# A change to a kernel

A Trainium2 kernel in raw Bass. Each change is traced through the code before it is run; then its result is given, and at the end why.

## The inputs

From the reference program:

~~~python
D_MODEL = 1024
BATCH = 1
SEQ = 256
DEPTH = 2
N_HEADS = 16
HEAD_DIM = D_MODEL // N_HEADS
Q_CHUNK = 64
NEG_INF = -1e30
LN_EPS = 1e-5
MOBA_BLOCK = 256
MOBA_TOPK = 3
NSA_KV_HEADS = 4
NSA_GROUP = N_HEADS // NSA_KV_HEADS
CMP_LEN = 32
CMP_STRIDE = 16
CMP_HIDDEN = 256
SLC_BLOCK = 64
SLC_TOPN = 16
SLC_LOCAL = 2
WINDOW = 512
REL_BUCKETS = 32
REL_MAX_DIST = 128
N_EXPERTS = 32
N_GROUPS = 8
EXPERTS_PER_GROUP = N_EXPERTS // N_GROUPS
TOP_K = 2
D_EXPERT = 512
MOE_BLOCK = 128
N_MOBA_LAYERS = (DEPTH + 1) // 2
N_NSA_LAYERS = DEPTH // 2
DEEPNORM_ALPHA = (2 * DEPTH) ** 0.25
DEEPNORM_BETA = (8 * DEPTH) ** -0.25
kernel_name = 'moba_nsa_deepnorm_grouped_moe'
_drawn_inputs = setup_inputs
def setup_inputs(seed: int = 0) -> dict:
    key = jax.random.key(seed)
    ks = jax.random.split(key, 20)
    nrm = lambda k, shape, s: jax.random.normal(k, shape, jnp.float32) * s
    HD = N_HEADS * HEAD_DIM
    d_in_nsa = HD + 6 * NSA_KV_HEADS * HEAD_DIM + 3 * N_HEADS
    return dict(
        x=nrm(ks[0], (BATCH, SEQ, D_MODEL), 1.0),
        rel_bias=nrm(ks[1], (REL_BUCKETS, N_HEADS), 0.5),
        router_w=nrm(ks[2], (D_MODEL, N_EXPERTS), D_MODEL ** -0.5),
        router_b=nrm(ks[3], (N_EXPERTS,), 0.01),
        ln_g=1.0 + nrm(ks[4], (DEPTH, 2, D_MODEL), 0.05),
        ln_b=nrm(ks[5], (DEPTH, 2, D_MODEL), 0.05),
        moba_w_in=nrm(ks[6], (N_MOBA_LAYERS, D_MODEL, 3 * HD), D_MODEL ** -0.5),
        moba_w_out=nrm(ks[7], (N_MOBA_LAYERS, HD, D_MODEL), DEEPNORM_BETA * HD ** -0.5),
        nsa_w_in=nrm(ks[8], (N_NSA_LAYERS, D_MODEL, d_in_nsa), D_MODEL ** -0.5),
        nsa_w_out=nrm(ks[9], (N_NSA_LAYERS, HD, D_MODEL), DEEPNORM_BETA * HD ** -0.5),
        nsa_pos_k=nrm(ks[10], (N_NSA_LAYERS, CMP_LEN, HEAD_DIM), 0.1),
        nsa_pos_v=nrm(ks[11], (N_NSA_LAYERS, CMP_LEN, HEAD_DIM), 0.1),
        nsa_ck_w1=nrm(ks[12], (N_NSA_LAYERS, CMP_LEN * HEAD_DIM, CMP_HIDDEN), (CMP_LEN * HEAD_DIM) ** -0.5),
        nsa_ck_w2=nrm(ks[13], (N_NSA_LAYERS, CMP_HIDDEN, HEAD_DIM), CMP_HIDDEN ** -0.5),
        nsa_cv_w1=nrm(ks[14], (N_NSA_LAYERS, CMP_LEN * HEAD_DIM, CMP_HIDDEN), (CMP_LEN * HEAD_DIM) ** -0.5),
        nsa_cv_w2=nrm(ks[15], (N_NSA_LAYERS, CMP_HIDDEN, HEAD_DIM), CMP_HIDDEN ** -0.5),
        moe_w_gate=nrm(ks[16], (DEPTH, N_EXPERTS, D_MODEL, D_EXPERT), D_MODEL ** -0.5),
        moe_w_up=nrm(ks[17], (DEPTH, N_EXPERTS, D_MODEL, D_EXPERT), D_MODEL ** -0.5),
        moe_w_down=nrm(ks[18], (DEPTH, N_EXPERTS, D_EXPERT, D_MODEL), DEEPNORM_BETA * D_EXPERT ** -0.5),
    )
def setup_inputs(seed=0):
    import zlib
    import numpy as np
    out = dict(_drawn_inputs(seed))
    spreads = {}
    factors = {'nsa_pos_k': 25.074, 'nsa_pos_v': 2.732}
    for name, (base, spread) in spreads.items():
        noise = np.random.default_rng([zlib.crc32(name.encode()), seed]).standard_normal(out[name].shape)
        drawn = base * np.exp(spread * noise) if base else spread * noise
        out[name] = __import__('jax').numpy.asarray(drawn.astype(out[name].dtype))
    for name, factor in factors.items():
        out[name] = (out[name] * factor).astype(out[name].dtype)
    return out
~~~

## The kernel

This version passes the check below. Parts that the changes do not touch are left out, as marked.

~~~python
from contextlib import ExitStack
import numpy as np
import concourse.bass as bass
from concourse import mybir
F32 = mybir.dt.float32
I32 = mybir.dt.int32
ALU = mybir.AluOpType
ACT = mybir.ActivationFunctionType
AX = mybir.AxisListType.X
P = 128
D = 1024
SEQ = 256
NT = SEQ // P
KT = D // P
HEADS, DH = 16, 64
KV = 4
GROUP = HEADS // KV
LAYERS = 2
# ... lines 19 to 22 left out
E, EG, NG = 32, 4, 8
# ... lines 24 to 26 left out
PAIRS = E // 2
SPARE_PAIR = 8
ALPHA = (2 * LAYERS) ** 0.25
EPS = 1e-5
# ... lines 31 to 42 left out
def shape_tables():
    p = np.arange(P)
    cols = {}
    cols["ident"] = np.eye(P)
# ... lines 47 to 50 left out
    cols["first32"] = np.tile(E - np.arange(E), (P, 1))
# ... lines 52 to 69 left out
def build(nc, x_in, rel_bias, router_w, router_b, ln_g, ln_b, moba_w_in, moba_w_out, nsa_w_in, nsa_w_out,
# ... lines 71 to 73 left out
    with ctx:
# ... lines 75 to 78 left out
        def sem2(name):
            return [sem(f"{name}_{l}") for l in range(LAYERS)]
# ... lines 81 to 85 left out
        xT = sb("xT", [P, KT, SEQ])
        work = sb("work", [P, 4 * 2048])
        tab = sb("tab", [P, place["bucket"][0]])
        softmax_area = sb("softmax_area", [P, SLOT])
        probs = softmax_area[:, 0:18 * P].rearrange("p (j k) -> p j k", k=3 * P)
        probsT = softmax_area[:, 18 * P:30 * P].rearrange("p (j k) -> p j k", k=3 * P)
        rel_w = sb("rel_w", [BUCKETS + 1, HEADS])
        router = sb("router", [P, (KT - 1) * E + P])
        gate_w = sb("gate_w", [P, (KT - 1) * 3 * HEADS + P])
        router_bias = sb("router_bias", [P, E])
# ... lines 96 to 107 left out
        job_scale = sb("job_scale", [P, 3, 2, NT])
        stats = sb("stats", [P, NT, 12])
        moments = sb("moments", [P, NT, 2])
        rstd = sb("rstd", [P, NT])
        one = sb("one", [P, 8, NT])
        slot_of = sb("slot_of", [P, NT, E])
        chosen = sb("chosen", [P, NT, E])
        weight = sb("weight", [P, NT, E])
        crowded = sb("crowded", [P, 1])
        crowded_i = sb("crowded_i", [P, 1], I32)
        bank = [ctx.enter_context(nc.psum_tensor(f"bank{i}", [P, 512], F32)) for i in range(8)]
# ... lines 119 to 121 left out
        def table(name, n=P):
            a, b = place[name]
            return tab[0:n, a:b]
        ident = table("ident")
# ... lines 126 to 136 left out
        cmp_pT = xT[:, 0:4, :]
# ... lines 138 to 147 left out
        route = work[:, 4864:5376].rearrange("p (k t e) -> p k t e", t=NT, e=E)
# ... lines 149 to 157 left out
        first_use = [0, len(moba_uses) + 3 * E]
        first_moe = [len(moba_uses), len(moba_uses) + 3 * E + len(nsa_uses)]
        USES_PER_PAIR = 6
        spare_roles = [(4, 5), (3, 4, 5)]
        spared = [first_moe[l] + SPARE_PAIR * USES_PER_PAIR + j for l in range(LAYERS) for j in spare_roles[l]]
        def loads_through(u):
            return 16 * (u // NSLOT + 1 - sum(v < u and v % NSLOT == u % NSLOT for v in spared))
        def spare_weights(j):
            if j == 5:
                halves = [x.rearrange("p a b -> p (a b)").rearrange("p (t n) -> p t n", t=2) for x in (oT, xT)]
# ... lines 168 to 191 left out
        max_ready, exp_ready, scale_ready, probs_dve, probs_pool = (
            sem2("max_ready"), sem2("exp_ready"), sem2("scale_ready"), sem2("probs_dve"), sem2("probs_pool"))
# ... lines 194 to 196 left out
        var_ready, std_ready, normed_tiles = sem("var_ready"), sem("std_ready"), sem("normed_tiles")
# ... lines 198 to 215 left out
        spread_ready, acc_added, acc_started = sem2("spread_ready"), sem2("acc_added"), sem2("acc_started")
# ... lines 217 to 219 left out
        ov_silu, ov_chain = sem2("ov_silu"), sem2("ov_chain")
        stored = sem("stored")
        freed = {}
        for l, uses in enumerate((moba_uses, nsa_uses)):
# ... lines 224 to 231 left out
        PAIR_USES = [("gate", 0), ("gate", 1), ("up", 0), ("up", 1), ("down", 0), ("down", 1)]
        def pair_freed(l, j, i):
            kind, _ = PAIR_USES[j]
# ... lines 235 to 256 left out
        def _(sp):
            def load_fixed(l, uses):
                for n, src in enumerate(uses):
# ... lines 260 to 290 left out
            def load_spares_late(l):
                src = weights_of(l, "down", 2 * SPARE_PAIR + 1)
                for half, (dst, sem_, n) in enumerate(((oT, mix_ready[l], 8), (xT, logits_ready[l], 1))):
# ... lines 294 to 297 left out
            sp.dma_start(tab[:, :], tables[:, 0:place["bucket"][0]]).then_inc(tables_loaded, 16)
            sp.dma_start(bucket_rows, tables[0:BUCKETS + 1, place["bucket"][0]:place["bucket"][1]]).then_inc(tables_loaded, 16)
            for l, uses in enumerate((moba_uses, nsa_uses)):
# ... lines 301 to 315 left out
                with sp.Fori(SPARE_PAIR + 2, PAIRS) as i:
# ... lines 317 to 320 left out
                with sp.If(flag > 0):
                    for j in range(USES_PER_PAIR):
                        sp.wait_ge(*pair_freed(l, j, PAIRS - 1))
                    with sp.Fori(0, E) as e:
                        sp.wait_ge(ov_pe[l], e * OV_PE + 1)
                        for s, kind in enumerate(("gate", "up", "down")):
                            sp.dma_start(slot_for(kind, s), weights_of(l, kind, e)).then_inc(ov_loaded[s][l], 16)
                    sp.wait_ge(ov_pe[l], E * OV_PE + 1)
# ... lines 329 to 335 left out
        def _(pool):
# ... lines 337 to 339 left out
            nc.gpsimd.memset(router[:, KT * E:], 0.0).then_inc(pads_ready, 1)
            nc.gpsimd.memset(gate_w[:, KT * 3 * HEADS:], 0.0).then_inc(pads_ready, 1)
            pool.dma_start(router[:, 0:KT * E].rearrange("p (t n) -> p t n", t=KT),
                           router_w.rearrange("(p t) n -> p t n", t=KT)).then_inc(small_loaded, 16)
            pool.dma_start(router_bias[:, :], bass.AP(tensor=router_b.tensor, offset=0, ap=[[0, P], [1, E]])).then_inc(small_loaded, 16)
            for b, src in enumerate((nsa_pos_k, nsa_pos_v)):
                pool.dma_start(pos_rows[:, b, :], src[0].rearrange("(l o) d -> l (o d)", o=2)).then_inc(small_loaded, 16)
            for b, src in enumerate((nsa_ck_w2, nsa_cv_w2)):
                pool.dma_start(cmp_w2[:, b, :, :], src[0].rearrange("(f p) d -> p f d", p=P)).then_inc(small_loaded, 16)
            pool.wait_ge(dist_copied, 1)
            pool.dma_start(dist_dram.ap(), dist_row).then_inc(dist_stored, 16)
            pool.wait_ge(dist_stored, 16)
            pool.dma_start(bias[:, :, :], bass.AP(tensor=dist_dram.ap().tensor, offset=0, ap=[[1, P], [BIAS_W, HEADS], [1, SEQ]])).then_inc(bias_loaded, 16)
            pool.dma_start(gate_w[:, 0:KT * 3 * HEADS].rearrange("p (t n) -> p t n", t=KT),
                           nsa_w_in[0][:, 2560:2608].rearrange("(p t) n -> p t n", t=KT)).then_inc(small_loaded, 16)
            def load_norm(k):
                if k:
                    pool.wait_ge(normed_tiles, NT * k)
                for w, src in enumerate((ln_g, ln_b)):
                    pool.dma_start(norm_w[:, w, :], bass.AP(tensor=src.tensor, offset=k * D, ap=[[0, P], [1, D]])).then_inc(norm_loaded, 16)
# ... lines 360 to 369 stand in the diff
                    nc.gpsimd.memset(cmp_in[:, :, :, KV * N_CMP:], 0.0).then_inc(pads_ready, 1)
                scale_probs(l)
                load_norm(2 * l + 1)
                if l + 1 < LAYERS:
                    load_norm(2 * l + 2)
        @block.tensor
        def _(pe):
            mm, tr = nc.tensor.matmul, nc.tensor.transpose
            def arrived(u):
                pe.wait_ge(loaded[slot_no(u)], loads_through(u))
            def transpose_x(n, tt):
                after(pe, xT_copied, 2 * (NT * n + tt))
                for half in range(2):
                    for t in range(4):
                        last = tr(bank[4 + half][:, t * P:(t + 1) * P], xs[:, tt, 4 * half + t::KT], ident)
                    last.then_inc(xT_ready, 1)
            def xT_here(n, tt):
                pe.wait_ge(xT_copied, 2 * (NT * n + tt + 1))
            def normed(l, n, tt):
                k = norm_tiles(l, n, tt)
# ... lines 390 to 392 left out
            def project_T(l, g, w, lhs_cols):
                proj_bank_free(l, g)
                for n, pick_cols in enumerate(lhs_cols):
                    for t in range(KT):
                        last = mm(bank[g % 2][:, n * SEQ:(n + 1) * SEQ], pick_cols(w, t), xT[:, t, :],
                                  start=(t == 0), stop=(t == KT - 1))
                return last
            def project_tok(l, g, w, tt, width=512):
                proj_bank_free(l, g)
                for t in range(KT):
                    last = mm(bank[g % 2][:, 0:width], xT[:, t, tt * P:(tt + 1) * P], w[:, t, 0:width],
# ... lines 404 to 407 left out
            def attention(l, job, compressed):
                n_steps = len(job_pairs[l])
                for s in range(n_steps + 3):
                    if s < n_steps:
# ... lines 412 to 414 left out
                        for a in range(2):
                            mm(bank[2 + a][:, 0:P], both[a]["q"][:, 0:P], both[a]["k"][:, 0:P], start=True, stop=True)
                        for a in range(2):
                            last = mm(bank[2 + a][:, P:3 * P], both[a]["q"][:, P:SEQ], both[a]["k"], start=True, stop=True)
# ... lines 419 to 424 left out
                    if 0 <= s - 2 < n_steps:
                        j = s - 2
                        pe.wait_ge(probs_dve[l], j + 1)
                        pe.wait_ge(probs_pool[l], j + 1)
                        after(pe, probsT_dve[l], j)
                        after(pe, probsT_act[l], j)
                        for a in range(2):
                            for b in range(3):
                                last = tr(bank[4 + a][:, b * P:(b + 1) * P], probs[:, 2 * (j % 3) + a, b * P:(b + 1) * P], ident)
                        last.then_inc(probsT_ready[l], 1)
                    if 0 <= s - 3:
# ... lines 436 to 441 left out
                        if br == 0:
                            after(pe, o_copied[l], m - 1)
                        ps = [bank[6 + m % 2][DH * a:DH * a + DH, :] for a in range(2)]
                        pt = [probsT[:, 2 * (j % 2) + a, :] for a in range(2)]
                        for a in range(2):
                            mm(ps[a][:, 0:SEQ], both[a]["v"](0), pt[a][:, 0:SEQ], start=br == 0, stop=False)
                        for a in range(2):
                            last = mm(ps[a][:, P:SEQ], both[a]["v"](1), pt[a][:, SEQ:3 * P], start=False, stop=final and not compressed)
                        if final and compressed:
                            for a in range(2):
                                last = compressed(2 * m + a, ps[a][:, 0:SEQ])
                        last.then_inc(pv_done[l], 1)
            def out_piece(l, k):
                c, tt, n = k // 4, k // 2 % 2, k % 2
                if k % 4 == 0:
                    arrived(first_moe[l] - 2 + c)
                    pe.wait_ge(o_copied[l], 4 * (c + 1))
                after(pe, mix_added[l], k - 1)
                w = slot4(first_moe[l] - 2 + c)
                for t in range(4):
# ... lines 462 to 467 stand in the diff
                    transpose_x(2 * l + 1, tt)
                    if tt == 0:
                        pe.wait_ge(small_loaded, SMALL_LOADS)
                        pe.wait_ge(pads_ready, 2)
                    xT_here(2 * l + 1, tt)
                    for t in range(KT):
# ... lines 474 to 485 stand in the diff
                for half in range(2):
                    after(pe, acc_added[l], 4 * (i - 2) + 2 + half)
                    for t in range(4):
                        for tt in range(NT):
                            last = mm(bank[half][:, t * P:(t + 1) * P], xs[:, tt, 4 * half + t::KT],
                                      pick[:, tt, :, :].rearrange("p e s -> p (e s)"), start=(tt == 0), stop=(tt == 1))
                    last.then_inc(gathered[l], 1)
            def gate_up(l, i, weights):
                pe.wait_ge(xg_dve[l], i + 1)
                pe.wait_ge(xg_act[l], i + 1)
                for k, done, read in ((0, gate_done, silu_ready), (1, up_done, hid_ready)):
                    after(pe, read[l], i)
                    w = [weights(2 * k + e) for e in range(2)]
                    for t in range(KT):
                        for e in range(2):
                            last = mm(bank[2 + k][e * CAP:(e + 1) * CAP, :], xgT[:, t, e * CAP:(e + 1) * CAP],
                                      w[e](t, 0, FF), start=(t == 0), stop=(t == KT - 1))
                    last.then_inc(done[l], 1)
            def transpose_hidden(l, i):
                pe.wait_ge(hid_ready[l], i + 1)
                after(pe, acc_added[l], 4 * (i - 1) + 1)
                for m in range(FT):
                    last = tr(bank[4][:, m * P:(m + 1) * P], hid[:, m * P:(m + 1) * P], ident)
                last.then_inc(hidT_psum[l], 1)
            def weights_by_slot(l, i):
                pe.wait_ge(pickw_ready[l], i + 1)
                after(pe, acc_added[l], 4 * i)
                for tt in range(NT):
                    last = tr(bank[7][:, tt * P:(tt + 1) * P], pick_w[:, tt, :, :].rearrange("p e s -> p (e s)"), ident)
                last.then_inc(pickwT_psum[l], 1)
            def down(l, i, weights):
                pe.wait_ge(hidT_ready[l], i + 1)
                w = [weights(4 + e) for e in range(2)]
                for n in range(2):
                    for m in range(FT):
                        for e in range(2):
                            last = mm(bank[5 + n][e * CAP:(e + 1) * CAP, :], hidT[:, m, e * CAP:(e + 1) * CAP],
                                      w[e](m, n * 512, (n + 1) * 512), start=(m == 0), stop=(m == FT - 1))
                    last.then_inc(down_done[l], 1)
            def spread(l, i):
# ... lines 526 to 528 left out
                for k, b in enumerate(SPREAD_BANKS):
                    tt, n = divmod(k, 2)
                    mm(bank[b][:, :], pick_wT[:, tt, :], y_slot[:, n * 512:(n + 1) * 512], start=True, stop=True).then_inc(spread_ready[l], 1)
            def experts(l):
# ... lines 533 to 555 left out
                with pe.Fori(SPARE_PAIR + 1, PAIRS - 1) as i:
                    pair(i, since=SPARE_PAIR + 1)
                pair(PAIRS - 1, last=True)
                spread(l, PAIRS - 1)
            def overflow(l):
                pe.wait_ge(flag_ready[l], 1)
                flag = pe.value_load(crowded_i[0:1, 0:1], min_val=0, max_val=1)
                with pe.If(flag > 0):
                    pe.wait_ge(acc_added[l], 4 * PAIRS)
                    tr(bank[6][:, 0:P], ident, ident).then_inc(ov_pe[l], 1)
                    with pe.Fori(0, E) as e:
                        for s in range(3):
                            pe.wait_ge(ov_loaded[s][l], 16 * e + 16)
                        for r in range(2):
# ... lines 570 to 572 left out
                            for half in range(2):
                                for t in range(4):
                                    for tt in range(NT):
                                        mm(bank[half][:, t * P:(t + 1) * P], xs[:, tt, 4 * half + t::KT],
                                           pick[:, tt, :, :].rearrange("p e s -> p (e s)"), start=(tt == 0), stop=(tt == 1))
                            for tt in range(NT):
                                last = tr(bank[2][:, tt * P:(tt + 1) * P], pick_w[:, tt, :, :].rearrange("p e s -> p (e s)"), ident)
# ... lines 580 to 582 left out
                            for k in range(2):
                                w = ring[:, k, :].rearrange("p (t n) -> p t n", t=KT)
                                for mt in range(FT):
                                    for t in range(KT):
                                        last = mm(bank[2 + k][:, mt * P:(mt + 1) * P], w[:, t, mt * P:(mt + 1) * P], xgT[:, t, :],
# ... lines 588 to 592 left out
                            for c in range(KT):
                                for mt in range(FT):
                                    last = mm(bank[4 + c // 4][:, (c % 4) * P:(c % 4 + 1) * P], w[:, mt, c * P:(c + 1) * P],
# ... lines 596 to 598 left out
                            for c in range(KT):
                                last = tr(bank[6 + c // 4][:, (c % 4) * P:(c % 4 + 1) * P], yT[:, c, :], ident)
                            last.then_inc(ov_pe[l], 1)
                            pe.wait_ge(ov_act[l], m + 2)
                            for tt in range(NT):
                                for c in range(2):
                                    last = mm(bank[6 * (1 - tt) + c][:, :], pick_wT[:, tt, :], y_slot[:, c * 512:(c + 1) * 512],
# ... lines 606 to 608 left out
                            tr(bank[6][:, 0:P], ident, ident).then_inc(ov_pe[l], 1)
# ... lines 610 to 614 left out
            mm(bank[6][0:HEADS, 0:BIAS_W], rel_w[:, :], bucket_rows, start=True, stop=True).then_inc(dist_ready, 1)
# ... lines 616 to 650 left out
            def nsa_group(g):
                if g == 2:
                    proj_bank_free(1, g)
                    for tt in range(NT):
                        for t in range(KT):
                            last = mm(bank[0][:, tt * P:(tt + 1) * P], xT[:, t, tt * P:(tt + 1) * P],
# ... lines 657 to 669 left out
                else:
                    proj_bank_free(1, g)
                    for tt in range(NT):
                        for t in range(KT):
                            last = mm(bank[g % 2][:, tt * 256:(tt + 1) * 256], xT[:, t, tt * P:(tt + 1) * P], w[:, t, 256:512],
# ... lines 675 to 678 left out
            for b in range(2):
                last = tr(bank[6][:, b * 16:(b + 1) * 16], pos_rows[:, b, :], ident[0:16, 0:16])
# ... lines 681 to 687 left out
            for lp in range(16):
                for b in range(2):
                    last = mm(bank[2][CMP_ROWS * b:CMP_ROWS * (b + 1), 0:CMP_HID], cmp_in[:, b, lp, :], slot16(u0 + 3 + b)[:, lp, :],
# ... lines 691 to 694 left out
            for f in range(2):
                last = tr(bank[3][:, f * P:(f + 1) * P], cmp_hid[:, f * P:(f + 1) * P], ident)
# ... lines 697 to 699 left out
            for f in range(2):
                for hp in (0, DH):
                    mm(bank[4][hp:hp + DH, 0:P], cmp_w2[:, 0, f, :], cmp_hidT[:, f, :], start=(f == 0), stop=(f == 1))
            for hkv in range(KV):
                at = CMP_ROWS + hkv * N_CMP
                for f in range(2):
                    for g in range(GROUP):
                        last = mm(bank[5][32 * g:32 * g + N_CMP, hkv * DH:(hkv + 1) * DH],
# ... lines 708 to 713 left out
            for tt in range(NT):
                for h in range(HEADS):
                    half = slice(DH * (h % 2), DH * (h % 2) + DH)
                    c = (tt * HEADS // 2 + h // 2) * 16
                    last = mm(bank[2 + h % 2][:, c:c + N_CMP],
# ... lines 719 to 724 left out
            for b in range(2):
                for tt in range(NT):
                    for g in (2 * b, 2 * b + 1):
                        last = tr(bank[4 + b][:, (g % 2) * SEQ + tt * P:(g % 2) * SEQ + (tt + 1) * P],
                                  cmp_p[:, tt, 4 * g:4 * g + 4, :].rearrange("p h n -> p (h n)"), ident)
# ... lines 730 to 739 left out
            def compressed(h, ps):
                hkv, g = divmod(h, GROUP)
                at = slice(32 * g, 32 * g + N_CMP)
                return mm(ps, cmp_val[at, hkv, :], cmp_pT[at, hkv, :], start=False, stop=True)
# ... lines 744 to 750 left out
        def _(dve):
            v = nc.vector
            links = [0]
            def link(ins):
                links[0] += 1
                ins.then_inc(dve_chain, 1)
                dve.wait_ge(dve_chain, links[0])
            def softmax_steps(l, scale):
                n_steps = len(job_pairs[l])
                for s in range(n_steps + 4):
                    if s < n_steps:
                        m, _ = job_pairs[l][s]
                        dve.wait_ge(scores_ready[l], s + 1)
                        after(dve, probsT_ready[l], s - 2)
                        for a in range(2):
                            for tt, (x, y) in enumerate(((0, P), (P, 3 * P))):
                                last = v.tensor_tensor_reduce(
                                    out=probs[:, 2 * (s % 3) + a, x:y], in0=bank[2 + a][:, x:y], in1=bias_for(2 * m + a, tt),
                                    scale=1.0, scalar=-3e38, op0=ALU.add, op1=ALU.max, accum_out=job_max[:, s % 3, a, tt:tt + 1])
                        last.then_inc(scores_read[l], 1)
                        dve.wait_ge(scores_read[l], s + 1)
                        v.tensor_scalar(job_max[:, s % 3, :, :], job_max[:, s % 3, :, :], -1.0, None, ALU.mult).then_inc(max_ready[l], 1)
                    if s >= 4 and (s - 3 == n_steps or job_pairs[l][s - 3][0] != job_pairs[l][s - 4][0]):
                        m = job_pairs[l][s - 4][0]
                        dve.wait_ge(pv_done[l], s - 3)
                        v.tensor_copy(oT[:, m, :], bank[6 + m % 2][:, 0:SEQ]).then_inc(o_copied[l], 1)
                    if 1 <= s <= n_steps:
                        j = s - 1
                        dve.wait_ge(exp_ready[l], j + 1)
                        ins = v.reciprocal(job_scale[:, j % 3, :, :], job_sum[:, j % 3, :, :])
                        if scale:
                            link(ins)
# ... lines 783 to 791 stand in the diff
                        j = s - 2
                        dve.wait_ge(probsT_ready[l], j + 1)
                        after(dve, pv_done[l], j - 1)
                        v.tensor_copy(probsT[:, 2 * (j % 2), :], bank[4][:, 0:3 * P]).then_inc(probsT_dve[l], 1)
            def beside_step(l, s):
                for kind, k in beside[l].get(s, []):
                    if kind == "out":
                        add_piece(l, k)
                    elif k % 2 == 0:
                        moba_copy(k)
            def add_piece(l, k):
                c, tt, n = k // 4, k // 2 % 2, k % 2
                a = acc[:, tt, n * 512:(n + 1) * 512]
                dve.wait_ge(mix_ready[l], k + 1)
                if c == 0:
                    v.scalar_tensor_tensor(a, xs[:, tt, n * 512:(n + 1) * 512], ALPHA, bank[k % 2][:, :], ALU.mult, ALU.add).then_inc(mix_added[l], 1)
                else:
                    dve.wait_ge(mix_added[l], k - 3)
# ... lines 810 to 819 stand in the diff
                link(v.reciprocal(rstd[:, tt:tt + 1], rstd[:, tt:tt + 1]))
                v.scalar_tensor_tensor(xs[:, tt, :], acc[:, tt, :], rstd[:, tt:tt + 1], norm_w[:, 1, :], ALU.mult, ALU.add).then_inc(normed_tiles, 1)
            def attention_norm(l):
                for tt in range(NT):
                    for n in range(2):
                        add_piece(l, 4 + 2 * tt + n)
# ... lines 826 to 831 stand in the diff
                    return x.unsqueeze(2).to_broadcast([P, NT, E])
                def flat_table(name, n):
                    return table(name).unsqueeze(1).to_broadcast([P, NT, n])
                pr = route[:, 0, :, :]
                dve.wait_ge(logits_ready[l], 1)
                link(v.tensor_tensor(pr, bank[6][:, 0:NT * P].rearrange("p (t e) -> p t e", e=P)[:, :, 0:E],
                                     router_bias[:, :].unsqueeze(1).to_broadcast([P, NT, E]), ALU.add))
                link(v.tensor_reduce(one[:, 0, :], pr, AX, ALU.max))
                v.tensor_tensor(pr, pr, wide(one[:, 0, :]), ALU.subtract).then_inc(logits_shifted[l], 1)
                dve.wait_ge(logits_exp[l], 1)
                link(v.tensor_reduce(one[:, 1, :], pr, AX, ALU.add))
                link(v.reciprocal(one[:, 2, :], one[:, 1, :]))
                link(v.tensor_tensor(pr, pr, wide(one[:, 2, :]), ALU.mult))
                g4 = pr.rearrange("p t (g e) -> p t g e", e=EG)
                pairs = [(small[:, 0, :, :], small[:, 1, :, :], 0), (small[:, 2, :, :], small[:, 3, :, :], 2)]
                for hi, lo, a in pairs:
                    v.tensor_tensor(hi, g4[:, :, :, a], g4[:, :, :, a + 1], ALU.max)
                    link(v.tensor_tensor(lo, g4[:, :, :, a], g4[:, :, :, a + 1], ALU.min))
                v.tensor_tensor(small[:, 4, :, :], small[:, 0, :, :], small[:, 2, :, :], ALU.max)
                v.tensor_tensor(small[:, 5, :, :], small[:, 0, :, :], small[:, 2, :, :], ALU.min)
                link(v.tensor_tensor(small[:, 6, :, :], small[:, 1, :, :], small[:, 3, :, :], ALU.max))
                link(v.tensor_tensor(small[:, 5, :, :], small[:, 5, :, :], small[:, 6, :, :], ALU.max))
                link(v.tensor_tensor(small[:, 7, :, :], small[:, 4, :, :], small[:, 5, :, :], ALU.add))
# ... lines 855 to 858 left out
                link(v.tensor_tensor(small[:, 0, :, :], small[:, 0, :, :], flat_table("first8", NG), ALU.mult))
                link(v.tensor_reduce(one[:, 3, :], small[:, 0, :, :], AX, ALU.max))
                link(v.tensor_tensor(small[:, 1, :, :], small[:, 0, :, :], wide8(one[:, 3, :]), ALU.is_equal))
                link(v.tensor_scalar(small[:, 2, :, :], small[:, 1, :, :], 4.0, -4.0, ALU.mult, ALU.add))
                cand = route[:, 1, :, :]
                link(v.tensor_tensor(cand.rearrange("p t (g e) -> p t g e", e=EG), g4,
                                     small[:, 2, :, :].unsqueeze(3).to_broadcast([P, NT, NG, EG]), ALU.add))
                hot = [route[:, 3, :, :], route[:, 4, :, :]]
                for k in range(2):
                    link(v.tensor_reduce(one[:, 4 + k, :], cand, AX, ALU.max))
                    link(v.tensor_tensor(route[:, 2, :, :], cand, wide(one[:, 4 + k, :]), ALU.is_equal))
                    link(v.tensor_tensor(route[:, 2, :, :], route[:, 2, :, :], flat_table("first32", E), ALU.mult))
                    link(v.tensor_reduce(one[:, 3, :], route[:, 2, :, :], AX, ALU.max))
                    link(v.tensor_tensor(hot[k], route[:, 2, :, :], wide(one[:, 3, :]), ALU.is_equal))
                    if k == 0:
                        link(v.scalar_tensor_tensor(cand, hot[0], -16.0, cand, ALU.mult, ALU.add))
                v.tensor_tensor(chosen[:, :, :], hot[0], hot[1], ALU.add).then_inc(chosen_ready[l], 1)
                link(v.tensor_tensor(one[:, 6, :], one[:, 4, :], one[:, 5, :], ALU.add))
                link(v.reciprocal(one[:, 7, :], one[:, 6, :]))
                for k in range(2):
                    link(v.tensor_tensor(one[:, 4 + k, :], one[:, 4 + k, :], one[:, 7, :], ALU.mult))
                    link(v.tensor_tensor(hot[k], hot[k], wide(one[:, 4 + k, :]), ALU.mult))
                link(v.tensor_tensor(weight[:, :, :], hot[0], hot[1], ALU.add))
                dve.wait_ge(ranks_ready[l], 1)
                ranks = bank[7][:, 0:NT * E].rearrange("p (t e) -> p t e", e=E)
                link(v.scalar_tensor_tensor(route[:, 5, :, :], ranks, 1.0, chosen[:, :, :], ALU.add, ALU.mult))
                link(v.tensor_scalar(slot_of[:, :, :], route[:, 5, :, :], -1.0, None, ALU.add))
                choice(l, 0)
                link(v.tensor_reduce(crowded[:, :], bank[7][:, NT * E:(NT + 1) * E], AX, ALU.max))
                link(v.tensor_scalar(crowded[:, :], crowded[:, :], float(CAP), None, ALU.is_gt))
                v.tensor_copy(crowded_i[:, :], crowded[:, :]).then_inc(flag_ready[l], 1)
            def choice(l, i):
                v.tensor_tensor(pick, table("slot").rearrange("p (e s) -> p e s", e=2).unsqueeze(1).to_broadcast([P, NT, 2, CAP]),
                                slot_of[:, :, bass.ds(2 * i, 2)].unsqueeze(3).to_broadcast([P, NT, 2, CAP]), ALU.is_equal).then_inc(pick_ready[l], 1)
            def experts(l):
                def hidden(i):
# ... lines 895 to 907 stand in the diff
                def copy_y(i):
                    dve.wait_ge(down_done[l], 2 * i + 1)
                    v.tensor_copy(y_slot[:, 0:512], bank[5][:, :]).then_inc(y_dve[l], 1)
                def pair(i, first, last):
                    if not first:
                        dve.wait_ge(pickwT_psum[l], i)
                    dve.wait_ge(pick_ready[l], i + 1)
                    v.tensor_tensor(pick_w, pick, weight[:, :, bass.ds(2 * i, 2)].unsqueeze(3).to_broadcast([P, NT, 2, CAP]),
                                    ALU.mult).then_inc(pickw_ready[l], 1)
                    if not last:
                        dve.wait_ge(pickw_ready[l], i + 1)
                        dve.wait_ge(gathered[l], 2 * i + 2)
                        choice(l, i + 1)
                    hidden(i)
                    if not first:
                        add(i - 1)
                    if not last:
                        copy_xg(i + 1)
                    copy_y(i)
                dve.wait_ge(flag_ready[l], 1)
                dve.wait_ge(acc_started[l], 1)
                copy_xg(0)
                pair(0, True, False)
# ... lines 931 to 938 stand in the diff
                flat = lambda x: x.rearrange("p t e s -> p t (e s)")
                with dve.If(flag > 0):
                    dve.wait_ge(ov_pe[l], 1)
                    with dve.Fori(0, E) as e:
                        for r in range(2):
                            n = e * 12 + 6 * r
                            k = e * 12 + 6 * r + 1
                            if r == 0:
                                dve.wait_ge(ov_pe[l], k)
                            v.tensor_scalar(route[:, 6, :, :], slot_of[:, :, :], -float(CAP + P * r), None, ALU.add).then_inc(ov_dve[l], 1)
                            dve.wait_ge(ov_dve[l], n + 1)
                            v.tensor_tensor(flat(pick), table("slot2").unsqueeze(1).to_broadcast([P, NT, P]),
                                            route[:, 6, :, bass.ds(e, 1)].to_broadcast([P, NT, P]), ALU.is_equal).then_inc(ov_chain[l], 1)
                            dve.wait_ge(ov_chain[l], e * 2 + r + 1)
                            v.tensor_tensor(flat(pick_w), flat(pick), weight[:, :, bass.ds(e, 1)].to_broadcast([P, NT, P]),
                                            ALU.mult).then_inc(ov_dve[l], 1)
                            dve.wait_ge(ov_pe[l], k + 1)
                            v.tensor_copy(xgT[:, 0:4, :].rearrange("p t s -> p (t s)"), bank[0][:, :])
                            v.tensor_copy(xgT[:, 4:8, :].rearrange("p t s -> p (t s)"), bank[1][:, :]).then_inc(ov_dve[l], 1)
                            dve.wait_ge(ov_silu[l], e * 2 + r + 1)
                            v.tensor_tensor(hid, silu, bank[3][:, :], ALU.mult).then_inc(ov_dve[l], 1)
                            dve.wait_ge(ov_pe[l], k + 3)
                            v.tensor_copy(yT[:, 0:4, :].rearrange("p t s -> p (t s)"), bank[4][:, :])
                            v.tensor_copy(yT[:, 4:8, :].rearrange("p t s -> p (t s)"), bank[5][:, :]).then_inc(ov_dve[l], 1)
                            dve.wait_ge(ov_pe[l], k + 5)
                            for tt in range(NT):
                                for c in range(2):
                                    a = acc[:, tt, c * 512:(c + 1) * 512]
# ... lines 967 to 979 stand in the diff
            v.tensor_copy(dist_row, bank[6][0:HEADS, 0:BIAS_W]).then_inc(dist_copied, 1)
            def moba_copy(g):
                u = g // 2
                hh = u // 3
                dve.wait_ge(proj_ready[0], g + 1)
                if u % 3 == 0:
                    ins = v.tensor_scalar(qT[:, 4 * hh:4 * hh + 2, :].rearrange("p m q -> p (m q)"), bank[0][:, :], DH ** -0.5, None, ALU.mult)
                elif u % 3 == 1:
                    ins = v.tensor_copy(kT[:, 4 * hh:4 * hh + 2, :].rearrange("p m q -> p (m q)"), bank[0][:, :])
                else:
                    ins = v.tensor_copy(v_tok[:, 0, hh * 512:(hh + 1) * 512], bank[0][:, :])
                ins.then_inc(proj_dve[0], 1)
            for g in (0, 2, 4):
                moba_copy(g)
            dve.wait_ge(bias_loaded, 16)
            softmax_steps(0, None)
            attention_norm(0)
            route_tokens(0)
            experts(0)
            overflow(0)
            expert_norm(0)
            def nsa_copy(g):
                dve.wait_ge(proj_ready[1], g + 1)
                if g == 0:
                    ins = copy_cmp_in(v.tensor_copy, 0, bank[0])
                elif g < 7:
                    c = g // 2 - 2
                    ins = v.tensor_scalar(qT[:, 4 * c + 2:4 * c + 4, :].rearrange("p m q -> p (m q)"), bank[0][:, :], DH ** -0.5, None, ALU.mult)
                else:
                    ins = v.tensor_copy(nsa_v[:, (g - 8) // 2, :, :].rearrange("p k n -> p (k n)"), bank[0][:, :])
                ins.then_inc(proj_dve[1], 1)
            nsa_copy(0)
            dve.wait_ge(gate_exp, 1)
            link(v.tensor_scalar(gates[:, :, :], gates[:, :, :], 1.0, None, ALU.add))
# ... lines 1014 to 1019 left out
            for b in range(2):
                last = v.tensor_tensor(cin[:, b, :, :], cin[:, b, :, :], pos_cols[:, b, :].unsqueeze(2).to_broadcast([P, 16, KV * N_CMP]), ALU.add)
# ... lines 1022 to 1033 left out
            for tt in range(NT):
                unseen = table("unseen")[:, 16 * tt:16 * tt + N_CMP].unsqueeze(1).to_broadcast([P, HEADS // 2, N_CMP])
                for odd in range(2):
                    link(v.tensor_tensor(cp[:, tt, odd::2, :],
                                         bank[2 + odd][:, tt * 128:(tt + 1) * 128].rearrange("p (h n) -> p h n", n=16)[:, :, 0:N_CMP],
                                         unseen, ALU.add))
# ... lines 1040 to 1043 left out
            link(v.tensor_reduce(cmp_sum[:, :, :], cp, AX, ALU.add))
            link(v.reciprocal(cmp_sum[:, :, :], cmp_sum[:, :, :]))
            gate3 = gates[:, :, :].rearrange("p t (h b) -> p t h b", b=3)
            link(v.tensor_tensor(cmp_sum[:, :, :], cmp_sum[:, :, :], gate3[:, :, :, 0], ALU.mult))
            for tt in range(NT):
                seen_tt = table("seen")[:, 16 * tt:16 * tt + N_CMP].unsqueeze(1).to_broadcast([P, HEADS, N_CMP])
                link(v.tensor_tensor(cp[:, tt, :, :], cp[:, tt, :, :], seen_tt, ALU.mult))
            v.tensor_tensor(cp, cp, cmp_sum[:, :, :].unsqueeze(3).to_broadcast([P, NT, HEADS, N_CMP]), ALU.mult).then_inc(cp_ready, 1)
# ... lines 1052 to 1061 left out
        def _(act):
            s_ = nc.scalar
            def xT_copy(n, tt):
                for half in range(2):
                    act.wait_ge(xT_ready, 2 * (NT * n + tt) + half + 1)
                    s_.copy(xT[:, 4 * half:4 * half + 4, tt * P:(tt + 1) * P],
                            bank[4 + half][:, :].rearrange("p (t q) -> p t q", q=P)).then_inc(xT_copied, 1)
            def softmax_steps(l):
                n_steps = len(job_pairs[l])
                for s in range(n_steps + 2):
                    if s < n_steps:
                        act.wait_ge(max_ready[l], s + 1)
                        for a in range(2):
                            for tt, (x, y) in enumerate(((0, P), (P, 3 * P))):
                                pr = probs[:, 2 * (s % 3) + a, x:y]
                                last = s_.activation(pr, pr, ACT.Exp, bias=job_max[:, s % 3, a, tt:tt + 1],
                                                     accum_out=job_sum[:, s % 3, a, tt:tt + 1])
                        last.then_inc(exp_ready[l], 1)
                    for kind, k in beside[l].get(s, []):
                        if kind == "proj" and k % 2 == 1:
                            moba_copy(k)
                    if s >= 2:
                        j = s - 2
                        act.wait_ge(probsT_ready[l], j + 1)
                        after(act, pv_done[l], j - 1)
                        s_.copy(probsT[:, 2 * (j % 2) + 1, :], bank[5][:, 0:3 * P]).then_inc(probsT_act[l], 1)
            def norm(l, n):
# ... lines 1089 to 1096 stand in the diff
                s_.mul(acc[:, :, :].rearrange("p t d -> p (t d)"), xs[:, :, :].rearrange("p t d -> p (t d)"), ALPHA).then_inc(acc_started[l], 1)
            def experts(l):
                def gated(i):
                    act.wait_ge(gate_done[l], i + 1)
                    after(act, hid_ready[l], i)
                    s_.activation(silu, bank[2][:, :], ACT.Silu).then_inc(silu_ready[l], 1)
                def copy_hidT(i):
                    act.wait_ge(hidT_psum[l], i + 1)
                    s_.copy(hidT.rearrange("p m s -> p (m s)"), bank[4][:, :]).then_inc(hidT_ready[l], 1)
                def copy_xg(i):
                    act.wait_ge(gathered[l], 2 * i + 2)
                    s_.copy(xgT[:, 4:8, :].rearrange("p t s -> p (t s)"), bank[1][:, :]).then_inc(xg_act[l], 1)
                def copy_pickwT(i):
                    act.wait_ge(pickwT_psum[l], i + 1)
                    s_.copy(pick_wT.rearrange("p t q -> p (t q)"), bank[7][:, 0:SEQ]).then_inc(pickwT_ready[l], 1)
                def copy_y(i):
                    act.wait_ge(down_done[l], 2 * i + 2)
                    s_.copy(y_slot[:, 512:1024], bank[6][:, :]).then_inc(y_act[l], 1)
                def pair(i, first, last):
                    gated(i)
# ... lines 1117 to 1123 left out
                with act.Fori(1, PAIRS - 1) as i:
                    pair(i, False, False)
                pair(PAIRS - 1, False, True)
            def overflow(l):
                act.wait_ge(flag_ready[l], 1)
                flag = act.value_load(crowded_i[0:1, 0:1], min_val=0, max_val=1)
                with act.If(flag > 0):
                    with act.Fori(0, E) as e:
# ... lines 1132 to 1142 left out
            for tt in range(NT):
                xT_copy(0, tt)
            def moba_copy(g):
# ... lines 1146 to 1148 left out
                if u % 3 == 0:
                    ins = s_.mul(qT[:, 4 * hh + 2:4 * hh + 4, :].rearrange("p m q -> p (m q)"), bank[1][:, :], DH ** -0.5)
                elif u % 3 == 1:
                    ins = s_.copy(kT[:, 4 * hh + 2:4 * hh + 4, :].rearrange("p m q -> p (m q)"), bank[1][:, :])
                else:
                    ins = s_.copy(v_tok[:, 1, hh * 512:(hh + 1) * 512], bank[1][:, :])
                ins.then_inc(proj_act[0], 1)
# ... lines 1156 to 1215 left out
~~~

## The check

Each version is built for the chip and then run in the instruction-level simulator with its race detector on. The run must end, and the outputs must be finite and agree with the reference within bounds. A version can fail by a data race, a semaphore race, a deadlock, NaN or inf, wrong values, a read of memory that it has not written, or a refusal by the build. The simulator fills memory that was never written with NaN and refuses most reads of bytes that still belong to an earlier tile.

## Change 1, to the kernel above

~~~diff
--- before.py
+++ after.py
@@ -360,10 +360,8 @@
             def scale_probs(l):
                 for s in range(len(job_pairs[l])):
                     pool.wait_ge(scale_ready[l], s + 1)
-                    for tt, (a, b) in enumerate(((0, P), (P, 3 * P))):
-                        pr = probs[:, 2 * (s % 3) + 1, a:b]
-                        last = nc.gpsimd.tensor_scalar(pr, pr, job_scale[:, s % 3, 1, tt:tt + 1], None, ALU.mult)
-                    last.then_inc(probs_pool[l], 1)
+                    pr = probs[:, 2 * (s % 3) + 1, 0:P]
+                    nc.gpsimd.tensor_scalar(pr, pr, job_scale[:, s % 3, 1, 0:1], None, ALU.mult).then_inc(probs_pool[l], 1)
             load_norm(0)
             for l in range(LAYERS):
                 if l:
@@ -462,6 +460,9 @@
                     last = mm(bank[k % 2][:, :], oT[:, 4 * c + t, tt * P:(tt + 1) * P], w[:, t, n * 512:(n + 1) * 512],
                               start=(t == 0), stop=(t == 3))
                 last.then_inc(mix_ready[l], 1)
+            def keep_warm(n):
+                for _ in range(n):
+                    mm(bank[2][:, :], ident, tab[:, 0:512], start=True, stop=True)
             def route_tokens(l):
                 for tt in range(NT):
                     normed(l, 0, tt)
@@ -474,12 +475,14 @@
                         last = mm(bank[6][:, tt * P:(tt + 1) * P], xT[:, t, tt * P:(tt + 1) * P], router[:, t * E:t * E + P],
                                   start=(t == 0), stop=(t == KT - 1))
                 last.then_inc(logits_ready[l], 1)
+                keep_warm(8)
                 pe.wait_ge(chosen_ready[l], 1)
                 mm(bank[7][:, 0:E], table("before"), chosen[:, 0, :], start=True, stop=True)
                 mm(bank[7][:, E:2 * E], table("ones"), chosen[:, 0, :], start=True, stop=False)
                 mm(bank[7][:, E:2 * E], table("before"), chosen[:, 1, :], start=False, stop=True)
                 mm(bank[7][:, 2 * E:3 * E], table("ones"), chosen[:, 0, :], start=True, stop=False)
                 mm(bank[7][:, 2 * E:3 * E], table("ones"), chosen[:, 1, :], start=False, stop=True).then_inc(ranks_ready[l], 1)
+                keep_warm(1)
             SPREAD_BANKS = [4, 0, 1, 7]
             def gather(l, i):
                 pe.wait_ge(pick_ready[l], i + 1)
@@ -783,9 +786,9 @@
                             ins = v.tensor_tensor(job_scale[:, j % 3, :, :], job_scale[:, j % 3, :, :], scale(*job_pairs[l][j]), ALU.mult)
                         ins.then_inc(scale_ready[l], 1)
                         dve.wait_ge(scale_ready[l], j + 1)
-                        for tt, (x, y) in enumerate(((0, P), (P, 3 * P))):
-                            pr = probs[:, 2 * (j % 3), x:y]
-                            last = v.tensor_scalar(pr, pr, job_scale[:, j % 3, 0, tt:tt + 1], None, ALU.mult)
+                        for a, tt, x, y in ((0, 0, 0, P), (0, 1, P, 3 * P), (1, 1, P, 3 * P)):
+                            pr = probs[:, 2 * (j % 3) + a, x:y]
+                            last = v.tensor_scalar(pr, pr, job_scale[:, j % 3, a, tt:tt + 1], None, ALU.mult)
                         last.then_inc(probs_dve[l], 1)
                     beside_step(l, s)
                     if 2 <= s < n_steps + 2:
@@ -810,10 +813,11 @@
                     v.tensor_tensor(a, a, bank[k % 2][:, :], ALU.add).then_inc(mix_added[l], 1)
             def count_half(tt, n):
                 return v.bn_stats(stats[:, tt, 6 * n:6 * n + 6], acc[:, tt, n * 512:(n + 1) * 512])
+            def variance(tt):
+                link(v.bn_aggr(moments[:, tt, :], stats[:, tt, :]))
+                v.tensor_scalar(rstd[:, tt:tt + 1], moments[:, tt, 1:2], EPS, None, ALU.add).then_inc(var_ready, 1)
             def norm_tile(l, n, tt):
                 k = norm_tiles(l, n, tt)
-                link(v.bn_aggr(moments[:, tt, :], stats[:, tt, :]))
-                v.tensor_scalar(rstd[:, tt:tt + 1], moments[:, tt, 1:2], EPS, None, ALU.add).then_inc(var_ready, 1)
                 dve.wait_ge(norm_loaded, 32 * (2 * l + n + 1))
                 v.scalar_tensor_tensor(acc[:, tt, :], acc[:, tt, :], moments[:, tt, 0:1], norm_w[:, 0, :], ALU.subtract, ALU.mult)
                 dve.wait_ge(std_ready, k)
@@ -826,6 +830,7 @@
                         dve.wait_ge(mix_added[l], 4 + 2 * tt + n + 1)
                         last = count_half(tt, n)
                     link(last)
+                    variance(tt)
                     norm_tile(l, 0, tt)
             def route_tokens(l):
                 def wide(x):
@@ -895,13 +900,18 @@
                     dve.wait_ge(up_done[l], i + 1)
                     dve.wait_ge(silu_ready[l], i + 1)
                     v.tensor_tensor(hid, silu, bank[3][:, :], ALU.mult).then_inc(hid_ready[l], 1)
-                def add(i):
+                def add(i, last=False):
                     after(dve, acc_added[l], 4 * i)
                     for k, b in enumerate((4, 0, 1, 7)):
                         tt, n = divmod(k, 2)
                         dve.wait_ge(spread_ready[l], 4 * i + k + 1)
                         c = acc[:, tt, n * 512:(n + 1) * 512]
                         v.tensor_tensor(c, c, bank[b][:, :], ALU.add).then_inc(acc_added[l], 1)
+                        if last:
+                            dve.wait_ge(acc_added[l], 4 * i + k + 1)
+                            ins = count_half(tt, n)
+                            if k == 3:
+                                link(ins)
                 def copy_xg(i):
                     dve.wait_ge(gathered[l], 2 * i + 1)
                     v.tensor_copy(xgT[:, 0:4, :].rearrange("p t s -> p (t s)"), bank[0][:, :]).then_inc(xg_dve[l], 1)
@@ -931,8 +941,7 @@
                 with dve.Fori(1, PAIRS - 1) as i:
                     pair(i, False, False)
                 pair(PAIRS - 1, False, True)
-                add(PAIRS - 1)
-                dve.wait_ge(acc_added[l], 4 * PAIRS)
+                add(PAIRS - 1, last=True)
             def overflow(l):
                 dve.wait_ge(flag_ready[l], 1)
                 flag = dve.value_load(crowded_i[0:1, 0:1], min_val=0, max_val=1)
@@ -967,13 +976,16 @@
                                     last = v.tensor_tensor(a, a, bank[6 * (1 - tt) + c][:, :], ALU.add)
                             last.then_inc(ov_dve[l], 1)
                             dve.wait_ge(ov_dve[l], n + 6)
+                    for tt in range(NT):
+                        for c in range(2):
+                            last = count_half(tt, c)
+                    last.then_inc(ov_chain[l], 1)
+                    dve.wait_ge(ov_chain[l], 2 * E + 1)
                 with dve.Else():
                     dve.nop()
             def expert_norm(l):
                 for tt in range(NT):
-                    for n in range(2):
-                        last = count_half(tt, n)
-                link(last)
+                    variance(tt)
                 for tt in range(NT):
                     norm_tile(l, 1, tt)
             dve.wait_ge(dist_ready, 1)
@@ -1089,8 +1101,11 @@
                 for tt in range(NT):
                     act.wait_ge(var_ready, norm_tiles(l, n, tt))
                     s_.activation(rstd[:, tt:tt + 1], rstd[:, tt:tt + 1], ACT.Sqrt).then_inc(std_ready, 1)
-                    if l + n < 2:
-                        xT_copy(2 * l + n + 1, tt)
+                    if n == 0:
+                        xT_copy(2 * l + 1, tt)
+                if n == 1 and l + 1 < LAYERS:
+                    for tt in range(NT):
+                        xT_copy(2 * l + 2, tt)
             def route_tokens(l):
                 act.wait_ge(logits_shifted[l], 1)
                 s_.activation(route[:, 0, :, :], route[:, 0, :, :], ACT.Exp).then_inc(logits_exp[l], 1)
~~~

### Trace

1. Hunks in order.
   - Pool `scale_probs`: only `probs[:, 2*(s%3)+1, 0:P]` with `job_scale[..., 1, 0:1]`; one `probs_pool` increment per step.
   - PE: new `keep_warm(n)`, matmuls of `ident` by `tab[:, 0:512]` into `bank[2]`; 8 after the logits, 1 after the ranks.
   - DVE softmax: three scalings, (a,tt) = (0,0), (0,1), (1,1); one `probs_dve` increment.
   - DVE: `variance(tt)` split out of `norm_tile`; called in `attention_norm` and `expert_norm`.
   - DVE `add(i, last)`: `bn_stats` into `stats` after each of the last pair's four adds.
   - DVE `overflow`: `bn_stats` repeated inside the If, with `ov_chain` to 2E+1.
   - DVE `expert_norm`: both variances first, then both tiles.
   - ACT `norm`: for n = 1, both square roots, then both `xT_copy(2*l+2, tt)`.

2. Split of the scaling. Each (a, tt) must be scaled exactly once. Pool takes (1,0), columns 0:128 of row 2*(s%3)+1. DVE takes (0,0), (0,1), (1,1): row 2*(j%3) columns 0:384 and row 2*(j%3)+1 columns 128:384. The four blocks cover both rows once and are disjoint. At j = 0 rows 0 and 1; at j = 2 rows 4 and 5; at j = 3 rows 0 and 1 again, within six rows. The scales are `job_scale[:, j%3, a, tt]`, matching the `job_sum` index of the Exp.

3. Is DVE's new access to row a = 1 ordered after ACT's Exp? DVE does `dve.wait_ge(exp_ready[l], j + 1)` before the reciprocal, and `exp_ready` sits on the last of four Exps, (a,tt) = (1,1). It also waits `scale_ready` j+1 before scaling. Pool's wait on `scale_ready` carries the same order. PE waits for both `probs_dve` j+1 and `probs_pool` j+1 before transposing. The increment is on the last of DVE's three, and the Trainium skill's PSUM page states that the VectorE queue is strict FIFO. For reuse, the score reduction at s = j+3 waits `probsT_ready` s-2 = j+1, and that transpose followed both scalings. The next write of `job_scale` in the same slot is at s = j+4, later still. Closed.

4. `keep_warm` operands. Does `tab` have 512 columns? Its width is `place["bucket"][0]`. `table()` reads from `tab` the entries `ident` (128), `before` and `ones` (each the stationary operand for an output over 128 partitions, so 128 wide), `slot` (2 x CAP = 128; CAP is 64 from the `[e*CAP:(e+1)*CAP]` halves of a bank with 128 slots) and `slot2` (128). That is already 640. All these must lie inside `tab`, so 0:512 is in bounds. One DMA writes `tab[:, :]` on all partitions, and PE has already used `ident` from it in `transpose_x`. Output is [128, 512] fp32, 2048 bytes, exactly one bank; contraction is 128 partitions. The operands are SBUF, the result PSUM: legal. Nothing reads the result.

5. Does anybody still use `bank[2]` when the 8 matmuls start? The bank's last content in attention is the scores, read by DVE's `tensor_tensor_reduce`. PE's transposes for the last j wait `probs_dve` j+1; DVE waited `scores_read` and issued that scaling later. So the reads finished before PE left attention. In layer 1 the compressed scores in `bank[2]` precede the attention scores. ACT's reads of `bank[2]` for silu belong to layer 0's experts: `hid_ready` comes after `silu_ready`, and PE has consumed the hidden tiles before layer 1. In `route_tokens` DVE reads `bank[6]` and `bank[7]`, not 2.

6. After: `gate_up(l, 0)` writes `bank[2]` next, with `start=(t == 0)` on each half. Both writers are PE, and the skill's tensor page says matmuls start and complete in program order. Each half's first matmul clears the bits of its quadrants; halves of 64 rows are whole quadrants, so stale warm-up data is overwritten. ACT reads only after `gate_done`. `logits_ready` is attached to the logits matmul before the warm-ups, and warm-ups read only `tab`, so the late spare load into `xT` does not meet them. `ranks_ready` likewise is unaffected. Closed.

7. `add(PAIRS-1, last=True)`, i = 15: `after` waits 60; k = 0..3 adds, increment to 61..64, each waited by `dve.wait_ge(acc_added[l], 4*i + k + 1)` before `bn_stats` of the same 512 columns. Those columns then hold all contributions, since `add(14)` ran inside `pair(15)`. The removed wait on 4*PAIRS = 64 is replaced by the k = 3 wait on 64. `link(ins)` follows the last statistic. Is `link` emitted in a loop, where the Python count would go wrong? The call is outside `dve.Fori`; the looped calls are `add(i - 1)` with `last=False`. The count matches.

8. Overflow taken. The last trip waits `ov_dve` n+6, where the six increments per (e, r) are the slot shift, `pick_w`, `xgT`, `hid`, `yT` and the acc add. So acc is final before the new statistics. `ov_chain` gets one increment per (e, r): 2E = 64, waits e*2+r+1 up to 64; the new one makes 65 and the wait is `2*E + 1` = 65. No other printed line increments `ov_chain`. The statistics overwrite those from step 7, already linked, on the same engine. Not taken: `nop`, and step 7's statistics stand, with acc unchanged. No `link` occurs in the branch, so `dve_chain` agrees on both paths.

9. `expert_norm`: variance(0), variance(1). `bn_aggr` reads `stats[:, tt, :]`, complete by step 7 or 8; it is linked before `rstd` is written. `var_ready` rises twice before any `std_ready` wait. ACT waits `norm_tiles(l, n, tt)` for each tile in turn; increments come from DVE alone and in order, so the threshold for tile 0 is met only by tile 0 or later ones. ACT's sqrt on column 0 and DVE's write of column 1 are different words. DVE `norm_tile` waits `std_ready` k before its reciprocal. `moments[:, tt, 0:1]` was covered by `link`.

10. ACT order for l = 0, n = 1: sqrt 0, sqrt 1, copies of x 2 for tiles 0 and 1. Deadlock? Sqrt 1 needs variance(1), which DVE issues before norm_tile(0), so no cycle. DVE's norm_tile(1) needs `std_ready`, already given, and the `norm_loaded` count that norm_tile(0) has already passed. PE's second `transpose_x` needs `xT_copied` from the first copy, which needs only the first transpose. For n = 0: sqrt 0, copy 0, sqrt 1, copy 1, while DVE runs variance(0), norm_tile(0), variance(1): as the waits demand. Cases with a copy: (0,0) index 1, (0,1) index 2, (1,0) index 3; the old test `l + n < 2` gave the same three and indices. Closed.

11. `attention_norm`: `link(last)`, `variance(tt)`, `norm_tile` reproduces the former instruction order exactly. `variance` and `count_half` are defined in the same function before their callers run.

12. Weighing: no fault was found. The riskiest new access is the warm-up write to `bank[2]`, closed by PE's `pe.wait_ge(probs_dve[l], j + 1)` behind the score reads and by `gate_done` in front of ACT's next read. Next is the moved statistics, closed by `dve.wait_ge(acc_added[l], 4 * i + k + 1)` and the 2E+1 wait. The forecast is that the version passes.

Verdict before the run: it passes the check (chance of passing: 93 in 100).

### Result

The version passed the check.

## Why change 1 passed

A near version failed with a data race:

~~~text
RaceCondition: Single-core race (core 0)
WRITE(xT) without proper synchronization with prior op READ(xT) which is PE instruction #361, but this WRITE is only synchronized with PE instructions through #353. The current op is SDMA packets on HWDGE queue of SP (qSPDynamicHW) engines 0,1,2,3,4,5,6,7,8,9,10,11,12,13,14,15 (#19 on engine 0).
Prior Instruction I-951 :  PE Matmult out=[dt.float32@bank2_set:[[512, 128], [1, 512]]] in=[dt.float32@xT_set:[[2048, 128], [1, 512]], dt.float32@tab_set:[[744, 128], [1, 128]]] start_tensor_calc=True stop_tensor_calc=True tile_size=(128, 128) tile_position=(0, 0) 
[cut]
~~~

From that version to this one:

~~~diff
--- before.py
+++ after.py
@@ -463,5 +463,5 @@
             def keep_warm(n):
                 for _ in range(n):
-                    mm(bank[2][:, :], ident, xT[:, 0:2, :].rearrange("p t q -> p (t q)"), start=True, stop=True)
+                    mm(bank[2][:, :], ident, tab[:, 0:512], start=True, stop=True)
             def route_tokens(l):
                 for tt in range(NT):
~~~

The riskiest addition is `keep_warm(8)`: its matmuls are issued after `last.then_inc(logits_ready[l], 1)`, so that increment does not cover what they read. `load_spares_late` pairs `xT` with a wait on `logits_ready[l]`, count 1, and then SP's DMA overwrites `xT`. Any later PE read of `xT` before that load is unprotected.

The line that keeps it right is `mm(bank[2][:, :], ident, tab[:, 0:512], start=True, stop=True)`: it reads only `tab`, whose one printed writer is the initial table DMA. The message gives `tab` a row of 744 elements, so columns 0:512 are inside.

The near version read `xT[:, 0:2, :]`, 512 columns, there. Its message names exactly this: a WRITE of `xT` from SP's queue against PE instruction #361, a matmul into `bank2` with `xT` and `tab` operands, while the write was synchronized with PE only through #353. The gap of 8 equals `keep_warm(8)`, so #353 is likely the logits matmul carrying the increment and #361 the eighth warm-up.

The rule comes from the code and the message: an increment on a compute instruction covers that instruction and the earlier compute instructions on that in-order engine, not those issued after it. Writes to `bank[2]` are kept apart by the `probs_dve` wait before and `gate_done` after.

On a chip. No chip run of this version is shown, and a pass in the simulator leaves that open.

The trace in hindsight. Step 6 decided it: "warm-ups read only `tab`, so the late spare load into `xT` does not meet them", which is the exact hazard of the near run. Step 12 ranked the `bank[2]` write and the moved statistics as riskiest and left the `xT` load out, though step 6 had closed it. Step 4 reached the width of `tab` by adding five entries (640) with the table definitions mostly left out; the message's 744 settles that doubt. Step 5's remark on compressed scores in layer 1 rests partly on left-out lines. The pass settles, for the simulator, the `ov_chain` count 2E + 1 = 65 only if the overflow branch was taken, which no output shows.

To carry over. When filler matmuls are added after an instruction whose increment releases a buffer to a DMA, check that their operands are not that buffer, since the increment does not cover later reads.
